# A change to a kernel

A Trainium2 kernel in Tile for eight cores. Each change is traced through the code before it is run; then its result is given, and at the end why.

## The inputs

From the reference program:

~~~python
D_MODEL = 1024
BATCH = 1
SEQ = 256
DEPTH = 2
CTX_LEN = 256
GRID_W = 64
EPS = 1e-6
N_MOD = 9
GROUP_W = 256
MIX_W = 4 * GROUP_W
FNET_HEADS = 4
FNET_HD = GROUP_W // FNET_HEADS
MLA_HEADS = 4
QK_NOPE = 64
QK_ROPE = 32
AXIS_ROPE = QK_ROPE // 2
V_HD = 64
Q_RANK = 192
KV_RANK = 128
ROPE_BASE = 10000.0
Q_BLOCK = 128
SGU_HEADS = 4
SGU_HD = GROUP_W // SGU_HEADS
SGU_CHUNK = 128
POOL_WINDOWS = (2, 4, 8, 16)
POOL_GROUPS = len(POOL_WINDOWS)
POOL_HD = GROUP_W // POOL_GROUPS
D_FF = 2816
OFF_F = 0
OFF_Q = OFF_F + GROUP_W
OFF_KV = OFF_Q + Q_RANK
OFF_KR = OFF_KV + KV_RANK
OFF_G = OFF_KR + QK_ROPE
OFF_P = OFF_G + 2 * GROUP_W
IN_W = OFF_P + GROUP_W
kernel_name = "hybrid_parallel_group_diffusion_block"
_drawn_inputs = setup_float32
def setup_float32(seed: int = 0) -> dict:
    key = jax.random.key(0)
    ks = iter(jax.random.split(key, 32))
    f32 = jnp.float32
    def nrm(shape, scale):
        return jax.random.normal(next(ks), shape, f32) * scale
    def gain(shape):
        return 1.0 + 0.1 * jax.random.normal(next(ks), shape, f32)
    n = DEPTH
    return {
        "x": nrm((BATCH, SEQ, D_MODEL), 1.0),
        "c": nrm((BATCH, D_MODEL), 1.0),
        "ctx": nrm((BATCH, CTX_LEN, D_MODEL), 1.0),
        "c_ctx": nrm((D_MODEL,), 1.0),
        "w_ada": nrm((n, D_MODEL, N_MOD * D_MODEL), 0.5 * D_MODEL ** -0.5),
        "b_ada": nrm((n, N_MOD * D_MODEL), 0.02),
        "g_ffn1": gain((n, D_MODEL)),
        "w13_ffn1": nrm((n, D_MODEL, 2 * D_FF), D_MODEL ** -0.5),
        "w2_ffn1": nrm((n, D_FF, D_MODEL), D_FF ** -0.5),
        "g_mix": gain((n, D_MODEL)),
        "w_in": nrm((n, D_MODEL, IN_W), D_MODEL ** -0.5),
        "w_fnet": nrm((n, FNET_HEADS, FNET_HD, FNET_HD), FNET_HD ** -0.5),
        "g_q": gain((n, Q_RANK)),
        "w_uq": nrm((n, Q_RANK, MLA_HEADS * (QK_NOPE + QK_ROPE)), Q_RANK ** -0.5),
        "g_kv": gain((n, KV_RANK)),
        "w_ukv": nrm((n, KV_RANK, MLA_HEADS * (QK_NOPE + V_HD)), KV_RANK ** -0.5),
        "g_sgu": gain((n, SGU_HEADS, SGU_HD)),
        "w_sgu": nrm((n, SGU_HEADS, SGU_CHUNK, SGU_CHUNK), SGU_CHUNK ** -0.5),
        "b_sgu": gain((n, SGU_HEADS, SGU_CHUNK)),
        "w_pool": nrm((n, POOL_GROUPS, POOL_HD, POOL_HD), POOL_HD ** -0.5),
        "s_pool": gain((n, GROUP_W)),
        "w_out": nrm((n, MIX_W, D_MODEL), MIX_W ** -0.5),
        "g_ffn2": gain((n, D_MODEL)),
        "w13_ffn2": nrm((n, D_MODEL, 2 * D_FF), D_MODEL ** -0.5),
        "w2_ffn2": nrm((n, D_FF, D_MODEL), D_FF ** -0.5),
        "g_final": gain((D_MODEL,)),
    }
def setup_float32(seed=0):
    import zlib
    import numpy as np
    out = dict(_drawn_inputs(seed))
    spreads = {}
    factors = {'ctx': 5.379,
     'g_q': 8.0,
     'g_kv': 8.0,
     'g_sgu': 3.531,
     'b_sgu': 3.822,
     's_pool': 3.063,
     'g_ffn2': 2.776}
    for name, (base, spread) in spreads.items():
        noise = np.random.default_rng([zlib.crc32(name.encode()), seed]).standard_normal(out[name].shape)
        drawn = base * np.exp(spread * noise) if base else spread * noise
        out[name] = jnp.asarray(drawn.astype(out[name].dtype))
    for name, factor in factors.items():
        out[name] = (out[name] * factor).astype(out[name].dtype)
    return out
def setup_inputs():
    return {k: jnp.asarray(v).astype(jnp.bfloat16) for k, v in setup_float32(0).items()}
~~~

## The kernel

This version passes the check below.

~~~python
import numpy as np
import ml_dtypes
from concourse import mybir
import concourse.bass as bass
BF = mybir.dt.bfloat16
F32 = mybir.dt.float32
FR = mybir.dt.float32r
AF = mybir.ActivationFunctionType
OP = mybir.AluOpType
AX = mybir.AxisListType
EPS = 1e-6
BIG = 1e18
L = 256
FF = 352
GROUP = [list(range(8))]
W8 = ("core_a", "core_b", "hbm")
def input_shard_spec():
    return {
        "x": (None, W8, None),
        "ctx": (None, W8, None),
        "c": (None, W8),
        "c_ctx": (W8,),
        "w_ada": (None, W8, None),
        "w2_ffn1": (None, W8, None),
        "w2_ffn2": (None, W8, None),
    }
def _tables():
    bf = ml_dtypes.bfloat16
    t = np.arange(L)
    ang = 2.0 * np.pi * ((t[:, None] * t[None, :]) % L) / L
    dft = np.stack([np.cos(ang), np.sin(ang)], 1) / 16.0
    dft_half = np.zeros((2, 128, 2, 2, 128), np.float32)
    for half in range(2):
        for ch in range(2):
            dft_half[half, :, ch] = dft[ch * 128:(ch + 1) * 128, :, half * 128:(half + 1) * 128]
    pool = np.zeros((8, 128, 2, 128), np.float32)
    for g, w in enumerate((2, 4, 8, 16)):
        lo = np.clip(t - w // 2, 0, L)
        hi = np.clip(t - w // 2 + w, 0, L)
        m = ((t[:, None] >= lo[None, :]) & (t[:, None] < hi[None, :])) / (hi - lo)[None, :]
        m = m - np.eye(L)
        for half in range(2):
            for ch in range(2):
                pool[half * 4 + g, :, ch] = m[ch * 128:(ch + 1) * 128, half * 128:(half + 1) * 128]
    inv = 10000.0 ** (-np.arange(0, 16, 2) / 16.0)
    cs = np.zeros((2, 32, L))
    for a, pos in enumerate((t // 64, t % 64)):
        an = inv[:, None] * pos[None, :]
        for p in range(2):
            cs[0, a * 16 + p * 8:a * 16 + p * 8 + 8] = np.cos(an)
            cs[1, a * 16 + p * 8:a * 16 + p * 8 + 8] = np.sin(an) * (1 if p else -1)
    kt = np.concatenate([cs[0], cs[1]], 0).astype(np.float32)
    qt = np.zeros((2, 128, 2, 128), np.float32)
    qt[:, :64] = 1.0
    for half in range(2):
        qt[half, 64:96, 0] = cs[0][:, half * 128:(half + 1) * 128]
        qt[half, 96:128, 0] = cs[1][:, half * 128:(half + 1) * 128]
    qt[:, 64:96, 1] = 1.0
    c = np.arange(64)
    an = 2.0 * np.pi * ((c[:, None] * c[None, :]) % 64) / 64
    cd = np.concatenate([np.cos(an), -np.sin(an)], 1) / 8.0
    ii = np.concatenate([np.zeros((64, 64)), np.tile(np.eye(32), (2, 2))], 1).astype(np.float32)
    return dict(dft=dft_half.astype(bf), pool=pool.astype(bf), kt=kt, qt=qt, cd=cd.astype(bf),
                ii=ii, eye=np.eye(128).astype(bf))
def kernel(tc, ins, outs):
    nc = tc.nc
    out = outs[0]
    V, S, P, G, D = nc.vector, nc.scalar, nc.tensor, nc.gpsimd, nc.sync
    pid = nc.partition_id()
    h = pid % 4
    half = pid // 4
    tabs = {k: nc.inline_tensor(v, name=f"tab_{k}") for k, v in _tables().items()}
    STR = ("x", "c")
    SI = {"x": 0, "c": 1}
    with tc.sbuf_pool(name="cst", bufs=1) as cst, \
         tc.sbuf_pool(name="wts", bufs=1) as wts, \
         tc.sbuf_pool(name="rcv", bufs=1) as rcv, \
         tc.sbuf_pool(name="wrk", bufs=1) as wrk, \
         tc.psum_pool(name="psm", bufs=8) as psm, \
         tc.manual_schedule():
        S.preload_act_table_set("natural_log_exp_and_others")
        def bank(s, shape, dt=F32):
            return psm.tile(shape, dt, name=f"ps{s}", tag="ps")
        def ctile(shape, dt, name):
            return cst.tile(shape, dt, name=name)
        def after(dma, inst):
            tc.add_manual_dep(dma.ins, inst.ins.name,
                              mybir.DependencyInfo(mybir.DependencyClass.Sync, mybir.DependencyReason.DATA),
                              reason="load pacing")
        pace = [None]
        def load(dst, src):
            d = D.dma_start(out=dst, in_=src)
            if pace[0] is not None:
                after(d, pace[0])
                pace[0] = None
        cc2 = ctile([128, 2], BF, "cc2")
        load(cc2[:, 0:1], ins["c"].rearrange("o p -> p o"))
        S.dma_start(out=cc2[:, 1:2], in_=ins["c_ctx"].rearrange("(p o) -> p o", o=1))
        ada_t = {}
        def load_ada(l, j):
            t = wts.tile([128, 3072], BF, name=f"ada{l}{j}", tag=f"ada{(l * 3 + j) % 2}")
            load(t[:], ins["w_ada"][l, :, j * 3072:(j + 1) * 3072])
            ada_t[l, j] = t
        load_ada(0, 0)
        xin = ctile([64, 1024], BF, "xin")
        S.dma_start(out=xin[0:32, :], in_=ins["x"][0])
        S.dma_start(out=xin[32:64, :], in_=ins["ctx"][0])
        eye = ctile([128, 128], BF, "eye")
        S.dma_start(out=eye[:], in_=tabs["eye"][:])
        stg1 = ctile([16, 128], BF, "stg1")
        load(stg1[:], ins["g_ffn1"].rearrange("l (c p) -> (l c) p", p=128))
        bstg = ctile([72, 2, 128], BF, "bstg")
        load(bstg[:], ins["b_ada"].rearrange("l (q p) -> q l p", p=128))
        stg = ctile([48, 128], BF, "stg")
        def load_gains():
            V.memset(stg[:], 0.0)
            for i, nme in enumerate(("g_mix", "g_ffn2")):
                load(stg[i * 16:(i + 1) * 16, :], ins[nme].rearrange("l (c p) -> (l c) p", p=128))
            load(stg[32:40, :], ins["g_final"].rearrange("(c p) -> c p", p=128))
            load(stg[40:42, :], ins["g_kv"][:, :])
            load(stg[42:44, :], ins["g_q"][:, 0:128])
            load(stg[44:46, 64:128], ins["g_q"][:, 128:192])
        def gains():
            ps = bank("c", [128, 48], BF)
            P.transpose(ps[:], stg[:], eye[0:48, 0:48])
            V.tensor_copy(vt[:, 16:64], ps[:])
        w13, w2, wst, wi, wo = {}, {}, {}, {}, {}
        def load_w13(l, f, k):
            if k == 0:
                w13[l, f] = wts.tile([128, 8, 2 * FF], BF, name=f"w13_{l}{f}", tag=f"w13_{(2 * l + f - 1) % 2}")
            src = ins[f"w13_ffn{f}"][l].rearrange("(c p) n -> p c n", p=128)
            load(w13[l, f][:, :, k * FF:(k + 1) * FF], src[:, :, bass.ds(pid * FF + k * 2816, FF)])
        def load_w2(l, f):
            t = wts.tile([128, 3, 1024], BF, name=f"w2_{l}{f}", tag=f"w2_{(2 * l + f - 1) % 2}")
            src = ins[f"w2_ffn{f}"][l]
            load(t[:, 0:2, :], src[0:256, :].rearrange("(c p) d -> p c d", p=128))
            load(t[0:96, 2, :], src[256:352, :])
            w2[l, f] = t
        tb = {}
        def load_tables():
            for nme, shape, dt, src in (
                ("kt", [64, 256], F32, tabs["kt"][:]),
                ("ii0", [64, 128], F32, tabs["ii"][:]),
                ("qt", [128, 2, 128], F32, tabs["qt"][bass.ds(half, 1)].rearrange("o p a b -> (o p) a b")),
                ("cd", [64, 128], BF, tabs["cd"][:]),
                ("dft", [128, 2, 2, 128], BF, tabs["dft"][bass.ds(half, 1)].rearrange("o p a b c -> (o p) a b c")),
                ("pool", [128, 2, 128], BF, tabs["pool"][bass.ds(pid, 1)].rearrange("o p a b -> (o p) a b")),
            ):
                t = ctile(shape, dt, f"t_{nme}")
                load(t[:], src)
                tb[nme] = t
        mp = {}
        def load_mix(l):
            t = wts.tile([128, 8, 608], BF, name=f"wst{l}", tag="wst")
            src = ins["w_in"][l].rearrange("(c p) n -> p c n", p=128)
            load(t[:, :, 0:352], src[:, :, 256:608])
            for o, b in ((352, 0), (416, 1120), (480, 608), (544, 864)):
                load(t[:, :, o:o + 64], src[:, :, bass.ds(h * 64 + b, 64)])
            wst[l] = t
            uq = wts.tile([128, 2, 96], BF, name=f"uqs{l}", tag="uqs")
            load(uq[:, 0, :], ins["w_uq"][l, 0:128, bass.ds(h * 96, 96)])
            load(uq[64:128, 1, :], ins["w_uq"][l, 128:192, bass.ds(h * 96, 96)])
            ukv = wts.tile([128, 128], BF, name=f"ukvs{l}", tag="ukvs")
            load(ukv[:], ins["w_ukv"][l, :, bass.ds(h * 128, 128)])
            sg = wts.tile([128, 128], BF, name=f"sg{l}")
            load(sg[:], ins["w_sgu"][l, bass.ds(h, 1)].rearrange("o p q -> (o p) q"))
            bs = wts.tile([128, 1], BF, name=f"bs{l}")
            load(bs[:], ins["b_sgu"][l, bass.ds(h, 1), :].rearrange("o p -> p o"))
            wf = wts.tile([64, 64], BF, name=f"wf{l}")
            load(wf[:], ins["w_fnet"][l, bass.ds(h, 1)].rearrange("o p q -> (o p) q"))
            wp = wts.tile([128, 64], BF, name=f"wp{l}")
            load(wp[64:128], ins["w_pool"][l, bass.ds(h, 1)].rearrange("o p q -> (o p) q"))
            sp = wts.tile([64, 1], BF, name=f"sp{l}")
            load(sp[:], ins["s_pool"][l:l + 1, bass.ds(h * 64, 64)].rearrange("o p -> p o"))
            gs = wts.tile([128, 64], BF, name=f"gs{l}")
            load(gs[:], ins["g_sgu"][l, bass.ds(h, 1), :].broadcast_to([128, 64]))
            mp[l] = dict(uqs=uq, ukvs=ukv, sg=sg, bs=bs, wf=wf, wp=wp, sp=sp, gs=gs)
        def load_wo(l):
            o = wts.tile([128, 2, 1024], BF, name=f"wo{l}", tag=f"wo{l}")
            for g, (p0, k) in enumerate(((0, 0), (64, 0), (64, 1), (0, 1))):
                load(o[p0:p0 + 64, k, :], ins["w_out"][l, bass.ds(h * 64 + g * 256, 64), :])
            wo[l] = o
        load_w13(0, 1, 0)
        zero = ctile([128, 128], F32, "zero")
        V.memset(zero[:], 0.0)
        ones = {}
        for nme, val in (("d", 1.0 / 1024), ("kv", 1.0 / 128), ("1", 1.0)):
            t = ctile([128, 128], BF if nme == "d" else FR, f"ones{nme}")
            V.tensor_scalar(t[:], zero[:], val, None, OP.add)
            ones[nme] = t
        cols = {}
        for i, val in enumerate((EPS, 192 * EPS)):
            cols[val] = ctile([128, 1], F32, f"col{i}")
            V.memset(cols[val][:], val)
        agb = {s: rcv.tile([128, 8, 8, 32], BF, name=f"ag_{s}") for s in STR}
        agm = {s: rcv.tile([128, 8, 8, 32], FR, name=f"agm_{s}") for s in STR}
        aab = {s: rcv.tile([128, 8, 8, 32], BF, name=f"aa_{s}") for s in STR}
        adb = {i: rcv.tile([128, 8, 48], F32, name=f"ad_{i}") for i in range(3)}
        allrcv = [t[:] for t in [*agb.values(), *agm.values(), *aab.values(), *adb.values()]]
        NSEM = 6 + 11 + 10 + 1
        with tc.collective(replica_groups=GROUP, shared_outs=allrcv, sems=NSEM) as cc:
            free = list(cc.sems)
            def bcast(dst, src, **pat):
                s = free.pop(0)
                inc = cc.remote_dma_broadcast_einops(dst, src, remote_sem=s, **pat)
                cc.wait_inc(s, inc, acquire=[dst])
            csil = ctile([128, 4], BF, "csil")
            cf = wrk.tile([128, 2], F32, name="cf")
            ce = wrk.tile([128, 2], F32, name="ce")
            S.activation(ce[:], cc2[:], AF.Exp, scale=-1.0)
            V.tensor_scalar(ce[:], ce[:], BIG, 1.0, OP.min, OP.add)
            V.reciprocal(ce[:], ce[:])
            V.tensor_tensor(cf[:], cc2[:], ce[:], OP.mult)
            V.tensor_copy(csil[:, 0:2], cf[:])
            V.tensor_tensor(csil[:, 2:4], cf[:], csil[:, 0:2], OP.subtract)
            vt = ctile([128, 64], F32, "vt")
            bada = ctile([128, 2, 72], F32, "bada")
            mods = {}
            def ada_send(l, j):
                ps = bank("c", [128, 24, 4])
                for q in range(24):
                    P.matmul(ps[:, q, :], ada_t[l, j][:, q * 128:(q + 1) * 128], csil[:], start=True, stop=True)
                hi = wrk.tile([128, 24, 2], F32, name="adh")
                V.tensor_copy(hi[:], ps[:, :, 0:2])
                part = wrk.tile([128, 24, 2], F32, name="adp")
                inst = V.tensor_tensor(part[:], hi[:], ps[:, :, 2:4], OP.add)
                bcast(adb[j][:], part[:].rearrange("p a b -> p (a b)"), repeat="R p f -> S p R f")
                return inst
            def ada_recv(l, j):
                red = wrk.tile([128, 48], F32, name="adr")
                V.tensor_reduce(red[:], adb[j][:].rearrange("p r f -> p f r"), AX.X, OP.add)
                m = ctile([128, 24, 2], F32, f"mod{l}{j}")
                V.tensor_tensor(m[:], red[:].rearrange("p (a b) -> p a b", b=2),
                                bada[:, l, j * 24:(j + 1) * 24].unsqueeze(2).to_broadcast([128, 24, 2]), OP.add)
                gi = (j * 16 + l * 8)
                V.scalar_tensor_tensor(m[:, 8:16, :], m[:, 8:16, :], 1.0,
                                       vt[:, gi:gi + 8].unsqueeze(2).to_broadcast([128, 8, 2]), OP.add, OP.mult)
                if j != 1:
                    V.tensor_scalar(m[:, 16:24, :], m[:, 16:24, :], 0.5, None, OP.mult)
                for s in STR:
                    si = SI[s]
                    mods[l, j, s] = (m[:, 8:16, si], m[:, 0:8, si], m[:, 16:24, si])
            hs = {}
            def bc(ap):
                return ap.unsqueeze(2).to_broadcast([128, 8, 32])
            def rstd_of(s):
                sq = wrk.tile([128, 8, 32], BF, name=f"sq{s}")
                S.activation(sq[:], hs[s][:], AF.Square)
                yield
                ps = bank(s, [128, 32])
                for d in range(8):
                    P.matmul(ps[:], ones["d"][:], sq[:, d, :], start=(d == 0), stop=(d == 7))
                rs = wrk.tile([128, 32], F32, name=f"rs{s}")
                S.activation(rs[:], ps[:], AF.Ln, bias=cols[EPS][:, 0:1])
                S.activation(rs[:], rs[:], AF.Exp, scale=-0.5)
                return rs
            nrm = {}
            def norm_send(s, l, j):
                A, Bt, _ = mods[l, j, s]
                hA = wrk.tile([128, 8, 32], F32, name=f"hA{s}")
                V.tensor_tensor(hA[:], hs[s][:], bc(A), OP.mult)
                rs = yield from rstd_of(s)
                V.tensor_tensor(hA[:], hA[:], rs[:].unsqueeze(1).to_broadcast([128, 8, 32]), OP.mult)
                xn = wrk.tile([128, 8, 32], FR if j == 1 else BF, name=f"xn{j == 1}{s}")
                inst = V.tensor_tensor(xn[:], hA[:], bc(Bt), OP.add)
                dst = (agm if j == 1 else agb)[s]
                bcast(dst[:], xn[:], repeat="R p a b -> S p R a b")
                nrm[s] = dst
                return inst
            def reduce_add(s, own_half):
                ps = bank(s, [128, 8, 32])
                aa = aab[s][:]
                if own_half:
                    aa = aa[:, bass.ds(half * 4, 4)]
                nsl = 4 if own_half else 8
                for r in range(nsl):
                    P.matmul(ps[:], eye[:], aa[:, r], start=(r == 0), stop=(r == nsl - 1))
                V.tensor_tensor(hs[s][:], hs[s][:], ps[:], OP.add)
            def turn(s, l, j):
                reduce_add(s, j == 2)
                yield
                return (yield from norm_send(s, l, j))
            def evac(part, ps, d0, nd, gate, on_act, same):
                for u in range(2) if same else (0,):
                    dst = part[:, u * 4:u * 4 + 4] if same else part
                    if on_act:
                        for e in range(nd):
                            inst = S.activation(dst[:, :, d0 + e, :], ps[:, e, :].rearrange("p (s t) -> p s t", t=32),
                                                AF.Copy, scale=gate[:, d0 + e:d0 + e + 1])
                    else:
                        sl = 4 if same else 8
                        inst = V.tensor_tensor(dst[:, :, d0:d0 + nd, :].rearrange("p s d t -> p d s t"),
                                               ps.rearrange("p d (s t) -> p d s t", t=32),
                                               gate[:, d0:d0 + nd].unsqueeze(2).unsqueeze(3).to_broadcast([128, nd, sl, 32]), OP.mult)
                return inst
            def ffn(s, l, f):
                gate = mods[l, 0 if f == 1 else 2, s][2]
                wa, wb, n = w13[l, f], w2[l, f], nrm[s]
                g = wrk.tile([128, 3, L], BF, name=f"g{s}")
                r = wrk.tile([128, 3, L], F32, name=f"r{s}")
                def up(k, m):
                    o, sz = k * FF + m * 128, 128 if m < 2 else 96
                    ps = bank(s, [128, L])[:sz]
                    for d in range(8):
                        P.matmul(ps, wa[:, d, o:o + sz], n[:, :, d, :], start=(d == 0), stop=(d == 7))
                    return ps
                pa, rr = [], []
                def exp(m):
                    rr.append(r[:128 if m < 2 else 96, m])
                    S.activation(rr[m], pa[m], AF.Exp, scale=-1.0)
                    V.tensor_scalar(rr[m], rr[m], BIG, 1.0, OP.min, OP.add)
                def ln(m):
                    S.activation(rr[m], rr[m], AF.Ln)
                def inv(m):
                    S.activation(rr[m], rr[m], AF.Exp, scale=-1.0)
                    V.tensor_tensor(rr[m], pa[m], rr[m], OP.mult)
                def gated(m):
                    pb = up(1, m)
                    V.tensor_tensor(g[:128 if m < 2 else 96, m, :], rr[m], pb, OP.mult)
                pa.append(up(0, 0))
                exp(0)
                ln(0)
                pa.append(up(0, 1))
                exp(1)
                inv(0)
                ln(1)
                yield
                pa.append(up(0, 2))
                exp(2)
                inv(1)
                ln(2)
                yield
                gated(0)
                inv(2)
                yield
                gated(1)
                yield
                gated(2)
                part = wrk.tile([128, 8, 8, 32], BF, name=f"part{s}")
                for d in range(8):
                    if d % 2 == 0:
                        ps = bank(s, [128, 2, L])
                    for i, k in enumerate(range(3)):
                        kz = 128 if k < 2 else 96
                        P.matmul(ps[:, d % 2, :], wb[:kz, k, d * 128:(d + 1) * 128], g[:kz, k, :], start=(i == 0), stop=(i == 2))
                    if d % 2 == 1:
                        inst = evac(part, ps[:], d - 1, 2, gate, d % 4 == 1, False)
                bcast(aab[s][:], part[:], rearrange="R p S a b -> S p R a b")
                return inst
            ii = ctile([64, 128], FR, "iir")
            def conv_in(l):
                w, t, cp = wts.tile([128, 8, 640], FR, name=f"wi{l}", tag="wi"), wst[l], G.tensor_copy
                wi[l] = w
                cp(w[:, :, 192:384], t[:, :, 128:320])
                cp(w[:, :, 128:160], t[:, :, 320:352])
                for a in range(2):
                    sv, dv = 320 + a * 16, 160 + a * 16
                    cp(w[:, :, dv:dv + 8], t[:, :, sv + 8:sv + 16])
                    cp(w[:, :, dv + 8:dv + 16], t[:, :, sv:sv + 8])
                cp(w[:, :, 0:128], t[:, :, 0:128])
                cp(w[:, :, 384:640], t[:, :, 352:608])
                p = mp[l]
                if l == 0:
                    cp(ii[:], tb["ii0"][:])
                us = p["uqs"]
                uq = wts.tile([128, 2, 128], FR, name=f"uq{l}", tag="uq")
                cp(uq[0:64, 1, :], zero[0:64, :])
                for k, q0 in ((0, 0), (1, 64)):
                    cp(uq[q0:, k, 0:96], us[q0:, k, :])
                    for a in range(2):
                        sv, dv = 64 + a * 16, 96 + a * 16
                        cp(uq[q0:, k, dv:dv + 8], us[q0:, k, sv + 8:sv + 16])
                        cp(uq[q0:, k, dv + 8:dv + 16], us[q0:, k, sv:sv + 8])
                p["uq"] = uq
                ukv = wts.tile([128, 192], FR, name=f"ukv{l}", tag="ukv")
                cp(ukv[:, 0:64], p["ukvs"][:, 0:64])
                cp(ukv[:, 64:128], zero[:, 0:64])
                cp(ukv[:, 128:192], p["ukvs"][:, 64:128])
                p["ukv"] = ukv
                bsf = wts.tile([128, 1], F32, name=f"bsf{l}")
                cp(bsf[:], p["bs"][:])
                p["bsf"] = bsf
                spf = wts.tile([128, 1], F32, name=f"spf{l}")
                G.memset(spf[:], 1.0)
                cp(spf[0:64], p["sp"][:])
                p["spf"] = spf
                rt2 = float(np.sqrt(2.0))
                gq = wts.tile([128, 2], F32, name=f"gq{l}")
                G.tensor_scalar(gq[:, 0:1], vt[:, 58 + l:59 + l], rt2, None, OP.mult)
                G.tensor_scalar(gq[64:128, 1:2], vt[64:128, 60 + l:61 + l], rt2, None, OP.mult)
                p["gq"] = gq
            def mix_setup(l):
                p = mp[l]
                ps = bank("c", [128, 256])
                P.matmul(ps[:, 0:128], p["sg"][:], eye[:], start=True, stop=True)
                P.matmul(ps[0:64, 128:192], tb["cd"][:, 0:64], p["wf"][:], start=True, stop=True)
                P.matmul(ps[0:64, 192:256], tb["cd"][:, 64:128], p["wf"][:], start=True, stop=True)
                sgT = wts.tile([128, 128], BF, name=f"sgT{l}")
                V.tensor_copy(sgT[:], ps[:, 0:128])
                p["sgT"] = sgT
                cw = wts.tile([128, 192], BF, name=f"cw{l}")
                V.memset(cw[:], 0.0)
                V.tensor_copy(cw[0:64, 0:128], ps[0:64, 128:256])
                V.tensor_copy(cw[64:128, 128:192], p["wp"][64:128])
                p["cw"] = cw
            def lnexp(ps, n, add, tag):
                rs = wrk.tile([128, n], F32, name=f"mrs{tag}")
                S.activation(rs[:], ps, AF.Ln, bias=cols[add][:, 0:1])
                S.activation(rs[:], rs[:], AF.Exp, scale=-0.5)
                return rs
            wz = ctile([128, 256], BF, "wz")
            V.memset(wz[:], 0.0)
            def warm(s, k):
                ps = bank(s, [128, L])
                for _ in range(k):
                    P.matmul(ps[:], ones["d"][:], wz[:], start=True, stop=True)
            kvs = {}
            qtiles = {s: [ctile([128, 2, 128], FR, f"qt{k}{s}") for k in range(2)] for s in STR}
            for s in STR:
                for t in qtiles[s]:
                    V.tensor_copy(t[0:64, 1, :], zero[0:64, :])
            def mix(s, l, kv_only=False):
                w, p, n = wi[l], mp[l], nrm[s]
                gate = mods[l, 1, s][2]
                p1 = bank(s, [128, L])
                for d in range(8):
                    P.matmul(p1[:], w[:, d, 256:384], n[:, :, d, :], start=(d == 0), stop=(d == 7))
                sq = wrk.tile([128, L], FR, name=f"kvsq{s}")
                S.activation(sq[:], p1[:], AF.Square)
                p1b = bank(s, [128, 512])
                for d in range(8):
                    P.matmul(p1b[:, 0:256], w[:, d, 128:256], n[:, :, d, :], start=(d == 0), stop=(d == 7))
                kr = wrk.tile([64, L], FR, name=f"kr{s}")
                kz = 64 if s == "x" else 32
                if s == "x":
                    V.tensor_tensor(kr[:], p1b[0:64, 0:256], tb["kt"][:], OP.mult)
                else:
                    V.tensor_copy(kr[0:32], p1b[0:32, 0:256])
                own = bass.ds(half * 128, 128)
                yield
                if not kv_only:
                    q2 = wrk.tile([128, 128], F32, name=f"q2{s}")
                    S.copy(q2[64:128, :], p1b[64:128, own])
                    p2 = bank(s, [128, 2, 256])
                    pq, pg, pf = p2[:, 0, own], p2[:, 1, own], p1b[:, 256:512]
                    for d in range(8):
                        P.matmul(p2[:, 0, :], w[:, d, 0:128], n[:, :, d, :], start=(d == 0), stop=(d == 7))
                yield
                p3 = bank(s, [128, L])
                P.matmul(p3[:], ones["kv"][:], sq[:], start=True, stop=True)
                rs = lnexp(p3[:], L, EPS, f"kv{s}")
                cn = wrk.tile([128, L], FR, name=f"ckv{s}")
                V.scalar_tensor_tensor(cn[:], p1[:], vt[:, 56 + l:57 + l], rs[:], OP.mult, OP.mult)
                if not kv_only:
                    for d in range(8):
                        P.matmul(p2[:, 1, :], w[:, d, 512:640], n[:, :, d, :], start=(d == 0), stop=(d == 7))
                    for d in range(8):
                        P.matmul(pf, w[:, d, 384:512], n[:, :, d, :], start=(d == 0), stop=(d == 7))
                    qsq, cq = qtiles[s]
                    S.activation(qsq[64:128, 1, :], q2[64:128], AF.Square)
                    S.activation(qsq[:, 0, :], pq, AF.Square)
                    x2 = wrk.tile([128, 128], F32, name=f"x2{s}")
                    S.activation(x2[:], pg, AF.Square)
                    V.tensor_scalar(cq[64:128, 1, :], q2[64:128], p["gq"][64:128, 1:2], None, OP.mult)
                    V.tensor_scalar(cq[:, 0, :], pq, p["gq"][:, 0:1], None, OP.mult)
                    V.tensor_scalar(x2[:], x2[:], 0.044715, 1.0, OP.mult, OP.add)
                    V.tensor_tensor(x2[:], x2[:], pg, OP.mult)
                yield
                p4 = bank(s, [128, 512])
                pk, pv, pu = p4[:, 0:256], p4[:, 256:384], p4[:, 384:512]
                if not kv_only:
                    p3b = bank(s, [128, 128])
                    P.matmul(p3b[:], ones["1"][:], qsq[:, 0, :], start=True, stop=False)
                    P.matmul(p3b[:], ones["1"][:], qsq[:, 1, :], start=False, stop=True)
                    tq = lnexp(p3b[:], 128, 192 * EPS, f"q{s}")
                    V.tensor_tensor(tq[:], tq[:], tb["qt"][:, SI[s], :], OP.mult)
                    S.activation(x2[:], x2[:], AF.Exp, scale=-2.0 * float(np.sqrt(2.0 / np.pi)))
                    V.tensor_scalar(x2[:], x2[:], BIG, 1.0, OP.min, OP.add)
                    zf = wrk.tile([128, L], BF, name=f"zf{s}")
                    S.copy(zf[:], pf)
                P.matmul(pk, ii[0:kz, :], kr[0:kz, :], start=True, stop=False)
                P.matmul(pk, p["ukv"][:, 0:128], cn[:], start=False, stop=True)
                for t in range(2):
                    P.matmul(pv[:, t * 64:(t + 1) * 64], cn[:, t * 128:(t + 1) * 128], p["ukv"][:, 128:192], start=True, stop=True)
                if not kv_only:
                    P.matmul(pu, p["uq"][:, 0, :], cq[:, 0, :], start=True, stop=False)
                    P.matmul(pu, p["uq"][:, 1, :], cq[:, 1, :], start=False, stop=True)
                kT = wrk.tile([128, L], FR, name=f"kT{s}")
                S.copy(kT[:], pk)
                vv = wrk.tile([128, 2, 64], BF, name=f"vv{s}")
                kvs[s] = (kT, vv)
                if kv_only:
                    V.tensor_copy(vv[:], pv.rearrange("p (a b) -> p a b", a=2))
                    return
                qT = wrk.tile([128, 128], FR, name=f"qT{s}")
                V.tensor_tensor(qT[:], pu, tq[:], OP.mult)
                V.tensor_copy(vv[:], pv.rearrange("p (a b) -> p a b", a=2))
                S.activation(x2[:], x2[:], AF.Ln)
                S.activation(x2[:], x2[:], AF.Exp, scale=-1.0)
                gl = wrk.tile([128, 128], BF, name=f"gl{s}")
                V.tensor_tensor(gl[:], pg, x2[:], OP.mult)
                yield
                p5 = bank(s, [128, 512])
                pA = p5[:, 0:384].rearrange("p (a b) -> p a b", a=2)
                for t in range(2):
                    P.matmul(pA[:, t, :], zf[:, t * 128:(t + 1) * 128], p["cw"][:], start=True, stop=True)
                P.matmul(p5[:, 384:512], gl[:], eye[:], start=True, stop=True)
                gt = wrk.tile([128, 128], BF, name=f"gt{s}")
                S.copy(gt[:], p5[:, 384:512])
                zA = wrk.tile([128, 2, 192], BF, name=f"zA{s}")
                V.tensor_copy(zA[:], pA)
                vsq = wrk.tile([128, 64], F32, name=f"vsq{s}")
                vs = wrk.tile([128, 1], F32, name=f"vs{s}")
                S.activation(vsq[:], gt[:, 64:128], AF.Square, scale=0.125, accum_out=vs[:])
                rv = lnexp(vs[:], 1, EPS, f"v{s}")
                vn = wrk.tile([128, 64], BF, name=f"vn{s}")
                V.scalar_tensor_tensor(vn[:], gt[:, 64:128], rv[:, 0:1], p["gs"][:], OP.mult, OP.mult)
                yield
                keys = [kvs[s]] + ([kvs["c"]] if s == "x" else [])
                nk = len(keys) * 256
                nch = nk // 128
                p6 = bank(s, [128, 512])
                for i, (kT_, _) in enumerate(keys):
                    P.matmul(p6[:, i * 256:(i + 1) * 256], qT[:], kT_[:], start=True, stop=True)
                mx = wrk.tile([128, 1], F32, name=f"mx{s}")
                V.tensor_reduce(mx[:], p6[:, 0:nk], AX.X, OP.max, negate=True)
                pe = wrk.tile([128, 512], BF, name=f"pe{s}")
                sm = wrk.tile([128, 1], F32, name=f"sm{s}")
                S.activation(pe[:, 0:nk], p6[:, 0:nk], AF.Exp, bias=mx[:, 0:1], accum_out=sm[:])
                rc = wrk.tile([128, 1], F32, name=f"rc{s}")
                V.reciprocal(rc[:], sm[:])
                dg = wrk.tile([128, 128], BF, name=f"dg{s}")
                V.tensor_scalar(dg[:], eye[:], rc[:, 0:1], None, OP.mult)
                p8 = bank(s, [128, 512])
                py = p8[:, 0:256].rearrange("p (a b) -> p a b", a=2)
                pz = p8[:, 256:320]
                for t in range(2):
                    P.matmul(py[0:64, 1, :], zA[:, t, 128:192], tb["pool"][:, t, :], start=(t == 0), stop=(t == 1))
                P.matmul(pz, p["sgT"][:], vn[:], start=True, stop=True)
                for i in range(4):
                    t, k = i % 2, i // 2
                    P.matmul(py[0:64, 0, :], zA[:, t, k * 64:(k + 1) * 64], tb["dft"][:, t, k, :], start=(i == 0), stop=(i == 3))
                su = wrk.tile([128, 64], BF, name=f"su{s}")
                V.scalar_tensor_tensor(su[:], pz, p["bsf"][:, 0:1], gt[:, 0:64], OP.add, OP.mult)
                yield
                p7 = bank(s, [128, 4, 128])
                for i in range(nch):
                    P.matmul(p7[:, i, :], pe[:, i * 128:(i + 1) * 128], dg[:], start=True, stop=True)
                pT = wrk.tile([128, 4, 128], BF, name=f"pT{s}")
                S.copy(pT[:, 0:nch, :], p7[:, 0:nch, :])
                P.matmul(py[64:128, 1, :], su[:], eye[:], start=True, stop=True)
                for i in range(nch):
                    P.matmul(py[64:128, 0, :], keys[i // 2][1][:, i % 2, :], pT[:, i, :], start=(i == 0), stop=(i == nch - 1))
                yT = wrk.tile([128, 2, 128], BF, name=f"yT{s}")
                V.tensor_scalar(yT[:, 1, :], py[:, 1, :], p["spf"][:, 0:1], None, OP.mult)
                S.copy(yT[:, 0, :], py[:, 0, :])
                yield
                part = wrk.tile([128, 8, 8, 32], BF, name=f"part{s}")
                for d in range(8):
                    if d % 4 == 0:
                        ps = bank(s, [128, 4, 128])
                    for i, k in enumerate((1, 0)):
                        P.matmul(ps[:, d % 4, :], wo[l][:, k, d * 128:(d + 1) * 128], yT[:, k, :], start=(i == 0), stop=(i == 1))
                    if d % 4 == 3:
                        inst = evac(part, ps[:], d - 3, 4, gate, d == 3, True)
                bcast(aab[s][:], part[:], rearrange="R p S a b -> S p R a b")
                return inst
            def step(g):
                try:
                    next(g)
                except StopIteration as e:
                    return e.value
            def run(g):
                while True:
                    try:
                        next(g)
                    except StopIteration as e:
                        return e.value
            pace[0] = ada_send(0, 0)
            load_w13(0, 1, 1)
            ps = bank("x", [128, 8, 64], BF)
            for d in range(8):
                P.transpose(ps[:, d, :], xin[:, d * 128:(d + 1) * 128], eye[0:64, 0:64])
            for s in STR:
                o = SI[s] * 32
                hs[s] = ctile([128, 8, 32], F32, f"h_{s}")
                V.tensor_copy(hs[s][:], ps[:, :, o:o + 32])
            ps = bank("c", [128, 16], BF)
            P.transpose(ps[:], stg1[:], eye[0:16, 0:16])
            V.tensor_copy(vt[:, 0:16], ps[:])
            for l in range(2):
                ps = bank("c", [128, 72], BF)
                P.transpose(ps[:], bstg[:, l, :], eye[0:72, 0:72])
                V.tensor_copy(bada[:, l, :], ps[:])
            ada_recv(0, 0)
            gs = {s: norm_send(s, 0, 0) for s in STR}
            for s in STR:
                step(gs[s])
            for s in STR:
                pace[0] = step(gs[s])
            warm("c", 22)
            load_w2(0, 1)
            load_gains()
            load_ada(0, 1)
            load_tables()
            load_mix(0)
            pace[0] = run(ffn("x", 0, 1))
            load_wo(0)
            load_ada(0, 2)
            load_w13(0, 2, 0)
            ada_send(0, 1)
            def pair(f, t):
                step(f)
                step(f)
                step(t)
                step(t)
                step(f)
                step(f)
                step(t)
                return run(f)
            f = ffn("c", 0, 1)
            step(f)
            gains()
            ada_recv(0, 1)
            conv_in(0)
            step(f)
            t = turn("x", 0, 1)
            step(t)
            step(t)
            step(f)
            step(f)
            step(t)
            pace[0] = run(f)
            load_w13(0, 2, 1)
            load_w2(0, 2)
            warm("x", 6)
            mx = mix("x", 0)
            step(mx)
            t = turn("c", 0, 1)
            step(t)
            step(mx)
            step(t)
            step(mx)
            pace[0] = step(t)
            load_mix(1)
            load_ada(1, 0)
            load_w13(1, 1, 0)
            load_w13(1, 1, 1)
            load_w2(1, 1)
            load_wo(1)
            load_ada(1, 1)
            mix_setup(0)
            step(mx)
            ada_send(0, 2)
            step(mx)
            mc = mix("c", 0)
            step(mc)
            step(mc)
            step(mc)
            step(mc)
            conv_in(1)
            step(mx)
            step(mc)
            ada_recv(0, 2)
            step(mc)
            step(mx)
            run(mx)
            run(mc)
            run(turn("x", 0, 2))
            ada_send(1, 0)
            run(turn("c", 0, 2))
            warm("x", 6)
            f = ffn("x", 0, 2)
            step(f)
            ada_recv(1, 0)
            pace[0] = run(f)
            load_ada(1, 2)
            ada_send(1, 1)
            pair(ffn("c", 0, 2), turn("x", 1, 0))
            mix_setup(1)
            ada_recv(1, 1)
            pair(ffn("x", 1, 1), turn("c", 1, 0))
            pair(ffn("c", 1, 1), turn("x", 1, 1))
            warm("x", 6)
            mx = mix("x", 1)
            step(mx)
            t = turn("c", 1, 1)
            step(t)
            step(mx)
            step(t)
            step(mx)
            pace[0] = step(t)
            load_w13(1, 2, 0)
            load_w13(1, 2, 1)
            load_w2(1, 2)
            step(mx)
            ada_send(1, 2)
            step(mx)
            ada_recv(1, 2)
            run(mix("c", 1, kv_only=True))
            run(mx)
            warm("c", 10)
            run(turn("x", 1, 2))
            warm("c", 14)
            run(ffn("x", 1, 2))
            reduce_add("x", False)
            g = rstd_of("x")
            step(g)
            hA = wrk.tile([128, 8, 32], F32, name="hAx")
            V.tensor_tensor(hA[:], hs["x"][:], bc(vt[:, 48:56]), OP.mult)
            rs = step(g)
            xo = wrk.tile([128, 8, 32], BF, name="xo")
            V.tensor_tensor(xo[:], hA[:], rs[:].unsqueeze(1).to_broadcast([128, 8, 32]), OP.mult)
            pt = bank("x", [128, 2, 128], BF)
            for d in range(8):
                q0 = (d // 2) * 32
                P.transpose(pt[q0:q0 + 32, d % 2, :], xo[:, d, :], eye[:], tile_position=(0, q0))
            ot = wrk.tile([128, 2, 128], BF, name="ot")
            V.tensor_copy(ot[:], pt[:])
            fin = agb["x"][:].rearrange("p r d t -> p r (d t)").rearrange("p r (a j) -> p r a j", a=2)
            bcast(fin, ot[:], repeat="R p a j -> S p R a j")
            for q in range(4):
                dst = out[0].rearrange("(r t) (q j) -> q t r j", t=32, j=256)
                (D, S)[q % 2].dma_start(out=dst[q], in_=fin[32 * q:32 * q + 32].rearrange("p r a j -> p r (a j)"))
~~~

## The check

Each version is built for the chip and then run in the instruction-level simulator with its race detector on. The run must end, and the outputs must be finite and agree with the reference within bounds. A version can fail by a data race, a semaphore race, a deadlock, NaN or inf, wrong values, a read of memory that it has not written, or a refusal by the build. The simulator fills memory that was never written with NaN and refuses most reads of bytes that still belong to an earlier tile. Tile gives a tile its slot at its first write; tiles of one tag take their slots in the order in which the code first writes them, while other ready work may be reordered; a deadlock over slots is found when the kernel is built.

## Change 1, to the kernel above

~~~diff
--- before.py
+++ after.py
@@ -150,13 +150,16 @@
                 load(t[:], src)
                 tb[nme] = t
         mp = {}
+        def load_in(l, part):
+            if part == 0:
+                wst[l] = wts.tile([128, 8, 608], BF, name=f"wst{l}", tag="wst")
+            t = wst[l]
+            src = ins["w_in"][l].rearrange("(c p) n -> p c n", p=128)
+            if part == 0:
+                load(t[:, :, 0:352], src[:, :, 256:608])
+            for o, b in (((352, 0), (416, 1120)), ((480, 608), (544, 864)))[part]:
+                load(t[:, :, o:o + 64], src[:, :, bass.ds(h * 64 + b, 64)])
         def load_mix(l):
-            t = wts.tile([128, 8, 608], BF, name=f"wst{l}", tag="wst")
-            src = ins["w_in"][l].rearrange("(c p) n -> p c n", p=128)
-            load(t[:, :, 0:352], src[:, :, 256:608])
-            for o, b in ((352, 0), (416, 1120), (480, 608), (544, 864)):
-                load(t[:, :, o:o + 64], src[:, :, bass.ds(h * 64 + b, 64)])
-            wst[l] = t
             uq = wts.tile([128, 2, 96], BF, name=f"uqs{l}", tag="uqs")
             load(uq[:, 0, :], ins["w_uq"][l, 0:128, bass.ds(h * 96, 96)])
             load(uq[64:128, 1, :], ins["w_uq"][l, 128:192, bass.ds(h * 96, 96)])
@@ -454,6 +457,7 @@
                 if not kv_only:
                     for d in range(8):
                         P.matmul(p2[:, 1, :], w[:, d, 512:640], n[:, :, d, :], start=(d == 0), stop=(d == 7))
+                    yield
                     for d in range(8):
                         P.matmul(pf, w[:, d, 384:512], n[:, :, d, :], start=(d == 0), stop=(d == 7))
                     qsq, cq = qtiles[s]
@@ -600,14 +604,14 @@
                 pace[0] = step(gs[s])
             warm("c", 22)
             load_w2(0, 1)
+            load_ada(0, 1)
+            load_in(0, 0)
+            pace[0] = run(ffn("x", 0, 1))
+            load_in(0, 1)
             load_gains()
-            load_ada(0, 1)
             load_tables()
             load_mix(0)
-            pace[0] = run(ffn("x", 0, 1))
             load_wo(0)
-            load_ada(0, 2)
-            load_w13(0, 2, 0)
             ada_send(0, 1)
             def pair(f, t):
                 step(f)
@@ -620,10 +624,10 @@
                 return run(f)
             f = ffn("c", 0, 1)
             step(f)
+            conv_in(0)
+            step(f)
             gains()
             ada_recv(0, 1)
-            conv_in(0)
-            step(f)
             t = turn("x", 0, 1)
             step(t)
             step(t)
@@ -631,17 +635,22 @@
             step(f)
             step(t)
             pace[0] = run(f)
+            load_ada(0, 2)
+            load_w13(0, 2, 0)
+            warm("x", 6)
+            mx = mix("x", 0)
+            step(mx)
+            t = turn("c", 0, 1)
+            step(t)
+            step(mx)
+            step(t)
+            step(mx)
+            pace[0] = step(t)
+            step(mx)
             load_w13(0, 2, 1)
             load_w2(0, 2)
-            warm("x", 6)
-            mx = mix("x", 0)
-            step(mx)
-            t = turn("c", 0, 1)
-            step(t)
-            step(mx)
-            step(t)
-            step(mx)
-            pace[0] = step(t)
+            load_in(1, 0)
+            load_in(1, 1)
             load_mix(1)
             load_ada(1, 0)
             load_w13(1, 1, 0)
@@ -653,7 +662,9 @@
             step(mx)
             ada_send(0, 2)
             step(mx)
+            warm("c", 8)
             mc = mix("c", 0)
+            step(mc)
             step(mc)
             step(mc)
             step(mc)
@@ -690,6 +701,7 @@
             step(t)
             step(mx)
             pace[0] = step(t)
+            step(mx)
             load_w13(1, 2, 0)
             load_w13(1, 2, 1)
             load_w2(1, 2)
~~~

### Trace

1. The diff, hunk by hunk.
 - `load_in(l, part)` takes the `wst` loads out of `load_mix`: part 0 allocates `wst{l}` (tag `wst`) and writes columns 0:352, 352:416 and 416:480; part 1 writes 480:544 and 544:608.
 - `mix` gains a `yield` between the gate matmuls into `p2[:, 1, :]` and the `pf` matmuls.
 - Before and after `ffn("x", 0, 1)`: `load_ada(0, 1)` and `load_in(0, 0)` go ahead; `load_in(0, 1)`, `load_gains()`, `load_tables()` and `load_mix(0)` go behind. `load_ada(0, 2)` and `load_w13(0, 2, 0)` leave this place.
 - `conv_in(0)` and a `step(f)` move ahead of `gains()` and `ada_recv(0, 1)`.
 - After `ffn("c", 0, 1)`: the two removed loads reappear, one `step(mx)` is added, and the w13/w2 loads and `load_in(1, ...)` follow the `c` turn.
 - `warm("c", 8)` and one `step(mc)` are added.
 - Layer 1 gets one more `step(mx)`.

2. `load_in`. Widths: 352 + 64·4 = 608, so both parts together cover the tile. `wst[l]` is set in part 0, and part 1 reads that entry. Layer 0 calls part 0, then part 1, both ahead of `conv_in(0)`. Layer 1 calls both ahead of `load_mix(1)` and `conv_in(1)`. `wst1` takes the single `wst` slot; its earlier holder is read only by `conv_in(0)`, already written by then. `load_mix` no longer uses `t` for w_in and still fills `mp[l]`. Closed.

3. The new `yield`. `mix` without `kv_only` now has these segments:
 - 1: `p1`, `p1b`.
 - 2: `p2` q part.
 - 3: `p3`, `cn`, gate matmuls.
 - 4: `pf`, squares, `cq`.
 - 5: `p4` to `gl`.
 - 6: `p5`.
 - 7: scores.
 - 8: `p7`, `yT`.
 - 9: output and broadcast.

 The yield lies inside `if not kv_only`, so `mix("c", 1, kv_only=True)` is unchanged, and `run` drains it anyway.

4. Step counts in layer 0. `mx` is stepped three times around the `c` turn, once more after `pace[0] = step(t)`, then twice around `ada_send(0, 2)`: segments 1 to 6. `mix_setup(0)` lies between segments 4 and 5; `p["cw"]` is first read in segment 6 and `p["sgT"]` in 7. `mc` gets five steps before `conv_in(1)`, so through segment 5. Does `conv_in(1)` reuse `wi`, `uq` or `ukv` while layer 0 still needs them? Last reads of `w` are in segment 4, and of `uq` and `ukv` in segment 5; both generators are past those. Later steps: `mx` 7, `mc` 6, `mc` 7, `mx` 8, `run(mx)` 9, `run(mc)` 8 and 9. `kvs["c"]` is set in `mc` segment 5, before `mx` segment 7 reads it. Closed.

5. Layer 1 counts: three steps, the extra one (4), then 5 and 6, then the `kv_only` run sets `kvs["c"]`, then `run(mx)` starts at 7. Closed.

6. PSUM slots. Every bank uses tag `ps` with 8 slots. Across the new yield `mx` holds `p1`, `p1b`, `p2` and `p3`, and the `c` turn's `reduce_add` and `rstd_of` banks bring it to at most six. Segment 4 allocates none. `warm("c", 8)` takes one bank with no reader, free once its matmuls end; around it `mx` is done through segment 6. `pf` shares bank `p1b` with columns 0:256, with disjoint columns: a `start` there clears bits, but the earlier group has already stopped. No cycle found.

7. Load order and tags. `ada01` has tag `ada1`, first use, so its early load waits for no earlier tile of that tag. `ada02` shares tag `ada0` with `ada00`, read by `ada_send(0, 0)` long before. `ada10` shares `ada1` with `ada01`, read by `ada_send(0, 1)`, traced earlier. `w13_02` has its own tag, column halves loaded before `ffn("x", 0, 2)`. The pacing instructions (`run(ffn...)`, `step(t)`) precede the loads they hold, and nothing those instructions need is behind them on the sync queue. Broadcast order and the pops from `free` do not change. Closed.

8. `conv_in(0)` ahead of `gains()`. Which bytes does `conv_in` read, and who wrote them?
 - `wst`, `uqs`, `ukvs`, `bs`, `sp`: loads traced earlier.
 - `tb["ii0"]`: set by `load_tables()`, earlier.
 - `zero`: written by the early memset.
 - `vt`: `G.tensor_scalar(gq[:, 0:1], vt[:, 58 + l:59 + l], rt2, None, OP.mult)` reads column 58 for l = 0, and the next line reads `vt[64:128, 60:61]`.

9. The writers of `vt` are two: `V.tensor_copy(vt[:, 0:16], ps[:])` in the prologue, and `V.tensor_copy(vt[:, 16:64], ps[:])` inside `gains()`. Columns 58 and 60 come only from the second. The order now reads `step(f)`, `conv_in(0)`, `step(f)`, `gains()`. Could reordering rescue the read? Dependencies follow the order of the code: the read precedes the write, so the edge is write-after-read and holds the `gains` copy behind the GpSimd reads. Loading `stg` earlier does not help, since the transpose and copy into `vt` are what fill these columns.

10. Is column 58 covered by anything else? `vt = ctile([128, 64], F32, "vt")` lies in pool `cst` with bufs=1 under its own name; there is no memset of it. So those bytes have never been written when GpSimd reads them, and the simulator holds NaN there. `p["gq"]` then scales `cq` in `mix` segment 4, so what was read would go on into `pu`, `qT`, the scores and the output.

11. Other users of the moved columns all come after `gains()`; among them `ada_recv(0, 1)` reads `vt[:, 16:24]`, `cn` reads `vt[:, 56:57]` in segment 3 later, and `conv_in(1)` reads columns 59 and 61. Those close. Only layer 0's `gq` is hit.

12. Weighing. One fault is found, certain on every schedule: `conv_in(0)` reads columns 58 and 60 of `vt` before `gains()` writes them. The first event is a read of never-written memory. The forecast is a failure by that read, with NaN as the alternative description of the same fault.

Verdict before the run: it reads memory that it has not written, or goes out of bounds (chance of passing: 2 in 100).

### Result

The version read memory that it had not written, or went out of bounds.

~~~text
concourse.bass_interp.WorkerFailure: Worker process crashed during simulation: 1 (exit code 1), 2 (exit code 1), 3 (exit code 1), 4 (exit code 1), 5 (exit code 1), 6 (exit code 1), 7 (exit code 1), 8 (exit code 1)
Worker 1 raised RuntimeError: Attempt to read data for sbuf tensor vt_169 (id: 32) accessed memory that's uninitialized
(The other workers' errors are in this exception's `raised`, and on stderr.)
~~~

## Trying a fix

Steps 8 to 10 found it. `vt_169` in worker 1's message is the tile `vt`; the uninitialized bytes are columns 58 and 60, which `conv_in(0)` reads for `gq`. A repair must trace `gains()` before that call, after `load_gains()`; the place just ahead of `conv_in(0)` serves.

~~~diff
--- before.py
+++ after.py
@@ -625,7 +625,7 @@
             f = ffn("c", 0, 1)
             step(f)
+            gains()
             conv_in(0)
             step(f)
-            gains()
             ada_recv(0, 1)
             t = turn("x", 0, 1)
~~~

Columns 16 to 63 of `vt` are now written before GpSimd reads 58 and 60. `conv_in(0)` still precedes `ada_recv(0, 1)` and the second `step(f)`. The transpose needs one bank beside the two held by `ffn("c", 0, 1)`, and its `stg` loads are paced only by the finished `x` feed-forward, so no wait cycle appears. The remaining risk is a hidden fault in the new yield or the load order; the segment counts leave none visible. Chance of passing: 92 in 100.

The patched version passed the check.

The run confirms that `gains()` ahead of `conv_in(0)` cures the fault; the patched version was not run on a chip. It gives up the place of the second `step(f)` before `gains()`. "must" is too strong: the `gq` lines could instead be moved behind `gains()`. Nor does `ffn("c", 0, 1)` need two banks throughout: `inv(0)`, in its first segment, is the last reader of `pa[0]`.

## Why change 1 failed

The rule is the check's refusal of unwritten reads. Tile orders conflicting accesses as the code writes them, so a later copy cannot supply an earlier read. Before the change `conv_in(0)` stood after `gains()`, and that order protected its reads. By the code, a chip would be harmed too (not run): layer 0's query gain would be made from leftover SBUF bytes, and `cq` would be scaled by it.

The trace in hindsight. The forecast was right, and by the true cause, which steps 8 to 10 establish.

Two steps are false in their words. Step 6: "Across the new yield `mx` holds `p1`, `p1b`, `p2` and `p3`". The last readers of `p1` and `p3` are traced in segment 3, ahead of that yield; only `p1b` and `p2` are used after it, so the bound of six stands. Step 7: "`w13_02` has its own tag". With `(2 * l + f - 1) % 2` it takes `w13_1`, which `w13_12` also takes; it is only the first user, so the harmless conclusion stands.

The segment and step counts in steps 3 to 5 recount correctly. The passing run of the patched version settles the doubts about slots and the extra `yield` only as far as the check goes.

To carry over. When a setup routine is moved ahead of another, list each column it reads from a shared tile and find the writer of those columns; an earlier write to other columns, here `vt[:, 0:16]`, does not cover them.
